# A change to a kernel

A Trainium2 kernel in Tile. Each change is traced through the code before it is run; then its result is given, and at the end why.

## The inputs

From the reference program:

~~~python
D_MODEL = 2048
BATCH = 1
SEQ = 512
DEPTH = 1
N_MIXERS = 4
HEAD_DIM = 64
N_HEADS = D_MODEL // HEAD_DIM
N_KV_HEADS = N_HEADS // 4
GQA_GROUP = N_HEADS // N_KV_HEADS
WINDOW = 128
Q_BLOCK = 128
DIFF_HEADS = D_MODEL // (2 * HEAD_DIM)
DIFF_V_DIM = 2 * HEAD_DIM
HGRN_HEAD_DIM = 128
HGRN_HEADS = D_MODEL // HGRN_HEAD_DIM
HGRN_CHUNK = 64
IDX_HEADS = 16
IDX_DIM = 64
TOPK_MAX = 256
D_FF = 5632
CONV_WIDTH = 3
NUM_BUCKETS = 32
MAX_DISTANCE = 128
RMS_EPS = 1e-6
N_SWA = len(range(0, DEPTH, N_MIXERS))
N_DIFF = len(range(1, DEPTH, N_MIXERS))
N_HGRN = len(range(2, DEPTH, N_MIXERS))
N_DSA = len(range(3, DEPTH, N_MIXERS))
SWA_SPLITS = (N_HEADS * HEAD_DIM, N_KV_HEADS * HEAD_DIM, N_KV_HEADS * HEAD_DIM)
SWA_IN = sum(SWA_SPLITS)
DIFF_SPLITS = (DIFF_HEADS * 2 * HEAD_DIM, DIFF_HEADS * 2 * HEAD_DIM, DIFF_HEADS * DIFF_V_DIM)
DIFF_IN = sum(DIFF_SPLITS)
HGRN_IN = 4 * HGRN_HEADS * HGRN_HEAD_DIM
DSA_IN = sum(DSA_SPLITS)
_drawn_inputs = setup_inputs
def setup_inputs(seed: int = 0) -> dict:
    key = jax.random.key(seed)
    ks = jax.random.split(key, 20)
    f32 = jnp.float32
    def dense(k, shape, fan_in):
        return jax.random.normal(k, shape, f32) * fan_in ** -0.5
    return {
        'x': jax.random.normal(ks[0], (BATCH, SEQ, D_MODEL), f32),
        'rel_bias_table': 0.3 * jax.random.normal(ks[1], (NUM_BUCKETS, N_HEADS), f32),
        'hgrn_lb_logits': 0.5 * jax.random.normal(ks[2], (DEPTH, HGRN_HEADS * HGRN_HEAD_DIM), f32),
        'norm_g': 1.0 + 0.02 * jax.random.normal(ks[3], (DEPTH, 4, D_MODEL), f32),
        'ffn_w_up': dense(ks[4], (DEPTH, D_MODEL, 2 * D_FF), D_MODEL),
        'ffn_conv': dense(ks[5], (DEPTH, CONV_WIDTH, 2 * D_FF), CONV_WIDTH),
        'ffn_w_down': dense(ks[6], (DEPTH, D_FF, D_MODEL), D_FF),
        'swa_w_in': dense(ks[7], (N_SWA, D_MODEL, SWA_IN), D_MODEL),
        'swa_w_out': dense(ks[8], (N_SWA, N_HEADS * HEAD_DIM, D_MODEL), N_HEADS * HEAD_DIM),
        'swa_sinks': 0.5 * jax.random.normal(ks[9], (N_SWA, N_HEADS), f32),
        'diff_w_in': dense(ks[10], (N_DIFF, D_MODEL, DIFF_IN), D_MODEL),
        'diff_w_out': dense(ks[11], (N_DIFF, DIFF_HEADS * DIFF_V_DIM, D_MODEL), DIFF_HEADS * DIFF_V_DIM),
        'diff_lambda': 0.1 * jax.random.normal(ks[12], (N_DIFF, 4, HEAD_DIM), f32),
        'diff_subln_g': 1.0 + 0.02 * jax.random.normal(ks[13], (N_DIFF, DIFF_V_DIM), f32),
        'hgrn_w_in': dense(ks[14], (N_HGRN, D_MODEL, HGRN_IN), D_MODEL),
        'hgrn_w_out': dense(ks[15], (N_HGRN, HGRN_HEADS * HGRN_HEAD_DIM, D_MODEL), HGRN_HEADS * HGRN_HEAD_DIM),
        'hgrn_norm_g': 1.0 + 0.02 * jax.random.normal(ks[16], (N_HGRN, HGRN_HEAD_DIM), f32),
        'dsa_w_in': dense(ks[17], (N_DSA, D_MODEL, DSA_IN), D_MODEL),
        'dsa_w_out': dense(ks[18], (N_DSA, N_HEADS * HEAD_DIM, D_MODEL), N_HEADS * HEAD_DIM),
    }
def setup_inputs(seed=0):
    import zlib
    import numpy as np
    out = dict(_drawn_inputs(seed))
    spreads = {}
    factors = {'swa_sinks': 4.139}
    for name, (base, spread) in spreads.items():
        noise = np.random.default_rng([zlib.crc32(name.encode()), seed]).standard_normal(out[name].shape)
        drawn = base * np.exp(spread * noise) if base else spread * noise
        out[name] = __import__('jax').numpy.asarray(drawn.astype(out[name].dtype))
    for name, factor in factors.items():
        out[name] = (out[name] * factor).astype(out[name].dtype)
    return out
~~~

## The kernel

This version passes the check below.

~~~python
import math
from contextlib import ExitStack
import numpy as np
import concourse.bass as bass
import concourse.tile as tile
from concourse import mybir
from concourse._compat import with_exitstack
from concourse.masks import make_identity
F32 = mybir.dt.float32
F32R = mybir.dt.float32r
AF = mybir.ActivationFunctionType
ALU = mybir.AluOpType
PSUM = bass.MemoryType.PSUM
DRAM = bass.MemoryType.DRAM
P = 128
D = 2048
S = 512
NT = S // P
KT = D // P
DFF = 5632
NF = DFF // P
HD = 64
NH = 32
NKV = 8
WIN = 128
NBUCK = 32
EPS = 1e-6
MASKED = -1.0e30
QH = P // 2
WK = P + QH
BLEN = 2 * P
FC = 4
ND = D // 512
@with_exitstack
def trunk(ctx, tc, xT, x, gcol, grow, table, onehot, masked, sinks, conv,
          wkv, wq, wo, wup, wdn, out):
    nc = tc.nc
    pool = lambda name, bufs, **kw: tc.tile_pool(name=name, bufs=bufs, **kw)
    const = ctx.enter_context(pool("const", 1))
    wraw = ctx.enter_context(pool("wraw", 2))
    wsp = ctx.enter_context(pool("wsp", 8))
    ps = ctx.enter_context(pool("ps", 1, space=PSUM))
    dr = ctx.enter_context(pool("dr", 1, space=DRAM))
    acts = ctx.enter_context(ExitStack())
    act = acts.enter_context(pool("act", 1))
    def bank(i):
        return ps.tile([P, 512], F32, name=f"b{i}", bufs=1)
    ah = act.tile([P, NT, KT, P], F32R, name="ah")
    al = act.tile([P, NT, KT, P], F32R, name="al")
    def split(hi, lo, src):
        nc.scalar.activation(hi, src, AF.Copy)
        nc.vector.tensor_tensor(lo, src, hi.bitcast(F32), ALU.subtract)
    def weights(dram, u):
        raw = wraw.tile([P, 1024], F32, name="raw")
        nc.sync.dma_start(raw, dram[u])
        hi = wsp.tile([P, 1024], F32R, name="wh")
        lo = wsp.tile([P, 1024], F32R, name="wl")
        split(hi, lo, raw)
        return hi, lo
    def mm(o, l, r, start, stop):
        tc.keep_in_program_order(nc.tensor.matmul(o, l, r, start=start, stop=stop))
    def flip(o, src):
        tc.keep_in_program_order(nc.tensor.transpose(o, src, ident))
    def prod(o, lhs, rhs, start, stop):
        (lh, ll), (rh, rl) = lhs, rhs
        mm(o, lh, rh, start, False)
        mm(o, lh, rl, False, False)
        mm(o, ll, rh, False, stop)
    def cols(w, k):
        return tuple(t[:, k * P:(k + 1) * P] for t in w)
    def wide(w, k):
        return tuple(t[:, k * 512:(k + 1) * 512] for t in w)
    def moving(kt, t0=0, t1=NT):
        return ah[:, t0:t1, kt, :], al[:, t0:t1, kt, :]
    def station(b, kt):
        return ah[:, b, kt, :], al[:, b, kt, :]
    def project(o, dram, u0):
        o3 = o.rearrange("p (a b) -> p a b", a=NT)
        for u in range(2):
            w = weights(dram, u0 + u)
            for k in range(8):
                kt = u * 8 + k
                prod(o3, cols(w, k), moving(kt), kt == 0, kt == KT - 1)
                yield
    def rstd(r, ss, n, work):
        v = work.tile([P, 4], F32, name="rs")
        nc.vector.tensor_scalar(v[:, 0:1], ss, 1.0 / n, EPS, ALU.mult, ALU.add)
        nc.scalar.activation(v[:, 1:2], v[:, 0:1], AF.Sqrt)
        nc.vector.reciprocal(v[:, 2:3], v[:, 1:2])
        nc.vector.scalar_tensor_tensor(v[:, 3:4], v[:, 2:3], v[:, 0:1], v[:, 2:3], ALU.mult, ALU.mult)
        nc.vector.tensor_scalar(v[:, 3:4], v[:, 3:4], -0.5, 1.5, ALU.mult, ALU.add)
        nc.vector.tensor_tensor(r, v[:, 2:3], v[:, 3:4], ALU.mult)
    gc = const.tile([P, KT], F32, name="gc")
    nc.scalar.dma_start(gc, gcol)
    ident = const.tile([P, P], F32, name="ident")
    make_identity(nc, ident)
    sink = const.tile([P, NKV, 2], F32, name="sink")
    cw = const.tile([P, 2 * NF, 3], F32, name="cw")
    od = dr.tile([3, 2, P, NT, 512], F32, name="od")
    ed = dr.tile([NH, BLEN], F32, name="ed")
    rd = dr.tile([NT, P], F32, name="rd")
    with ExitStack() as att:
        one = att.enter_context(pool("one", 1))
        rc = one.tile([P, NT], F32, name="rc")
        rb = one.tile([P, S], F32, name="rb")
        vs = one.tile([P, NT, NKV, P], F32R, name="vs")
        kn = one.tile([P, 4, S], F32, name="kn")
        pts = [one.tile([P, 2, 2, 2 * P], F32, name=f"pt{i}") for i in range(2)]
        with ExitStack() as ph:
            pa = ph.enter_context(pool("pa", 3))
            def token_half(b, h, ss):
                r = pa.tile([P, 1024], F32, name="xr")
                nc.sync.dma_start(r, x[b * P:(b + 1) * P, h * 1024:(h + 1) * 1024])
                nc.scalar.activation(r, r, AF.Square, accum_out=ss[:, h:h + 1])
                if h == 1:
                    nc.vector.tensor_tensor(ss[:, 0:1], ss[:, 0:1], ss[:, 1:2], ALU.add)
                    rstd(rc[:, b:b + 1], ss[:, 0:1], D, pa)
            def x_slice(kt, src):
                src = src.rearrange("p (a b) -> p a b", a=NT)
                nc.scalar.activation(ah[:, :, kt, :], src, AF.Copy, scale=gc[:, kt:kt + 1])
                nc.vector.scalar_tensor_tensor(al[:, :, kt, :], src, gc[:, kt:kt + 1],
                                               ah[:, :, kt, :].bitcast(F32), ALU.mult, ALU.subtract)
            r = pa.tile([P, 1024], F32, name="xr")
            oh, mk, tb = r[:NBUCK, :BLEN], r[:NH, BLEN:2 * BLEN], r[:NBUCK, 2 * BLEN:2 * BLEN + NH]
            nc.scalar.dma_start(tb, table)
            nc.scalar.dma_start(oh, onehot)
            nc.scalar.dma_start(mk, masked)
            pe = bank(7)
            mm(pe[:NH, :BLEN], tb, oh, True, True)
            nc.vector.tensor_tensor(mk, pe[:NH, :BLEN], mk, ALU.add)
            nc.scalar.dma_start(ed, mk)
            pkv = [bank(i) for i in range(8)]
            ss = None
            for kt in range(KT):
                if kt == 0:
                    for h in range(2):
                        r = pa.tile([P, 512], F32, name="xs")
                        nc.sync.dma_start(r, xT[:, h * 512:(h + 1) * 512])
                        if h == 0:
                            w = weights(wkv, 0)
                        x_slice(h, r)
                elif kt % 2 == 0:
                    r = pa.tile([P, 1024], F32, name="xr")
                    nc.sync.dma_start(r, xT[:, kt * 512:(kt + 2) * 512])
                    for h in range(2):
                        x_slice(kt + h, r[:, h * 512:(h + 1) * 512])
                if kt:
                    w = weights(wkv, kt)
                if kt == 1:
                    for e in range(2):
                        nc.scalar.dma_start(sink[e * HD:(e + 1) * HD],
                                            sinks[e:e + 1].to_broadcast([HD, 2 * NKV]).rearrange("p (j g) -> p j g", g=2))
                    nc.scalar.dma_start(cw, conv)
                if 4 <= kt < 12:
                    if kt % 2 == 0:
                        ss = pa.tile([P, 2], F32, name="ss")
                    token_half((kt - 4) // 2, kt % 2, ss)
                if kt == 12:
                    nc.scalar.dma_start(rd.rearrange("b p -> p b"), rc)
                    nc.scalar.dma_start(rb, rd.rearrange("b p -> (b p)")[None, :].to_broadcast([P, S]))
                for i in range(4):
                    o3 = pkv[i].rearrange("p (a b) -> p a b", a=NT)
                    prod(o3, cols(w, i), moving(kt), kt == 0, kt == KT - 1)
                for b in range(NT):
                    prod(pkv[4 + b], station(b, kt), wide(w, 1), kt == 0, kt == KT - 1)
            for i in range(4):
                nc.vector.tensor_tensor(kn[:, i, :], pkv[i], rb, ALU.mult)
        kvp = att.enter_context(pool("kvp", 2))
        sp = att.enter_context(pool("sp", 3))
        two = att.enter_context(pool("two", 2))
        small = att.enter_context(pool("small", 4))
        nc.gpsimd.memset(pts[0], 0.0)
        nc.gpsimd.memset(pts[1], 0.0)
        for b in range(NT):
            vn = two.tile([P, 512], F32, name="qn")
            nc.vector.tensor_scalar_mul(vn, pkv[4 + b], rc[:, b:b + 1])
            v4 = vn.rearrange("p (j e d) -> p j e d", e=2, d=HD)
            t4 = vs[:, b].rearrange("p (j e) (s d) -> p j e s d", e=2, s=2)
            for e in range(2):
                nc.scalar.activation(t4[:, :, e, e, :], v4[:, :, e, :], AF.Copy)
                nc.vector.tensor_tensor(t4[:, :, e, 1 - e, :], v4[:, :, e, :],
                                        t4[:, :, e, e, :].bitcast(F32), ALU.subtract)
        xk = {}
        bias = {}
        def keys(j):
            i, e = divmod(j, 2)
            a, b = slice(e * HD, (e + 1) * HD), slice((1 - e) * HD, (2 - e) * HD)
            t = kvp.tile([P, 2, S], F32R, name="xk")
            src = kn[a, i, :]
            nc.scalar.activation(t[a, e, :], src, AF.Copy)
            nc.scalar.activation(t[b, 1 - e, :], src, AF.Copy)
            hi = t[a, e, :].bitcast(F32)
            nc.vector.tensor_tensor(t[b, e, :], src, hi, ALU.subtract)
            nc.vector.tensor_tensor(t[a, 1 - e, :], src, hi, ALU.subtract)
            xk[j] = t
            bias[j] = two.tile([P, 2, WK], F32, name="bias")
            for e in range(2):
                nc.scalar.dma_start(bias[j][e * HD:(e + 1) * HD],
                                    bass.AP(tensor=ed.tensor, offset=ed.offset + (4 * j + e) * BLEN,
                                            ap=[[1, HD], [2 * BLEN, 2], [1, WK]]))
        sq = {}
        def proj_q(t):
            pq = bank(t % 2)
            yield from project(pq, wq, 2 * t)
            qn = two.tile([P, S], F32, name="qn")
            nc.vector.scalar_tensor_tensor(qn, pq, HD ** -0.5, rb, ALU.mult, ALU.mult)
            s2 = sp.tile([P, 2 * NT, 2, QH], F32R, name="sq")
            for e in range(2):
                a, b = slice(e * HD, (e + 1) * HD), slice((1 - e) * HD, (2 - e) * HD)
                src = qn[a].rearrange("p (b q) -> p b q", q=QH)
                nc.scalar.activation(s2[a, :, e, :], src, AF.Copy)
                nc.vector.tensor_tensor(s2[b, :, e, :], src, s2[a, :, e, :].bitcast(F32), ALU.subtract)
            sq[t] = s2
        o32 = {}
        class Unit:
            def __init__(self, u):
                self.u = u
                self.j, self.n = divmod(u, NT)
                self.pt = pts[u % 2]
                self.th = {}
            def span(self, s):
                if self.n:
                    return QH * s, WK
                return P, QH * (s + 1)
            def scores(self, s):
                j, n = self.j, self.n
                if s == 0:
                    self.st = small.tile([P, 4, 4], F32, name="st")
                st, pt = self.st, self.pt
                k0, nk = self.span(s)
                pc = bank(2 + (2 * self.u + s) % 3).rearrange("p (g k) -> p g k", g=2)
                for g in range(2):
                    q = sq[2 * j + g][:, 2 * n + s].rearrange("p e q -> p (e q)")
                    for v in range(2):
                        key = xk[j][:, v, (n - 1) * P + k0:(n - 1) * P + k0 + nk]
                        mm(pc[:, g, :nk], q, key, v == 0, v == 1)
                for g in range(2):
                    m = 2 * s + g
                    nc.vector.tensor_tensor_reduce(pt[:, s, g, k0:k0 + nk], pc[:, g, :nk],
                                                   bias[j][:, g, :nk][:, ::-1], 1.0,
                                                   sink[:, j, g:g + 1], ALU.add, ALU.max, st[:, 0, m:m + 1])
                if s == 0:
                    return
                nc.vector.tensor_scalar_mul(st[:, 1, :], st[:, 0, :], -1.0)
                for m in range(4):
                    k0, nk = self.span(m // 2)
                    p = pt[:, m // 2, m % 2, k0:k0 + nk]
                    nc.scalar.activation(p, p, AF.Exp, bias=st[:, 1, m:m + 1], accum_out=st[:, 2, m:m + 1])
                d3 = st[:, 3, :].rearrange("p (s g) -> p s g", s=2)
                nc.vector.tensor_tensor(d3, sink[:, j, None, :].to_broadcast([P, 2, 2]),
                                        st[:, 0, :].rearrange("p (s g) -> p s g", s=2), ALU.subtract)
                nc.scalar.activation(st[:, 3, :], st[:, 3, :], AF.Exp)
                nc.vector.tensor_tensor(st[:, 2, :], st[:, 2, :], st[:, 3, :], ALU.add)
                nc.vector.reciprocal(st[:, 2, :], st[:, 2, :])
                for m in range(4):
                    k0, nk = self.span(m // 2)
                    p = pt[:, m // 2, m % 2, k0:k0 + nk]
                    nc.vector.tensor_scalar_mul(p, p, st[:, 2, m:m + 1])
            def turn(self, c):
                if c == 0 and self.n == 0:
                    return
                pp = bank(5 + c)
                for m in range(4):
                    flip(pp[:, m * P:(m + 1) * P], self.pt[:, m // 2, m % 2, c * P:(c + 1) * P])
                th = two.tile([P, 512], F32R, name="th")
                tl = two.tile([P, 512], F32R, name="tl")
                split(th, tl, pp)
                self.th[c] = th, tl
            def values(self, c):
                j, n = self.j, self.n
                if c == 0 and n == 0:
                    return
                if c == 0 or n == 0:
                    self.po = bank(7)
                v = vs[:, n - 1 + c, j, :]
                for k in range(2):
                    mm(self.po, v, self.th[c][k], k == 0 and (c == 0 or n == 0), c == 1 and k == 1)
                if c == 0:
                    return
                i, e = divmod(j, 2)
                if e == 0:
                    o32[n] = two.tile([P, 512], F32, name="o32", bufs=4)
                o, po = o32[n], self.po
                a, b = slice(e * HD, (e + 1) * HD), slice((1 - e) * HD, (2 - e) * HD)
                nc.scalar.activation(o[a], po[b], AF.Copy)
                nc.vector.tensor_tensor(o[a], po[a], o[a], ALU.add)
                if e == 0:
                    return
                if i == 3:
                    hi, lo = ah[:, n, 12:16, :], al[:, n, 12:16, :]
                else:
                    hi = two.tile([P, 4, P], F32R, name="oh", bufs=1)
                    lo = two.tile([P, 4, P], F32R, name="ol", bufs=1)
                src = o.rearrange("p (s g q) -> p s g q", s=2, q=QH)
                split(hi.rearrange("p g (s q) -> p s g q", s=2), lo.rearrange("p g (s q) -> p s g q", s=2), src)
                if i < 3:
                    for v, t in enumerate((hi, lo)):
                        nc.sync.dma_start(od[i, v, :, n, :], t.bitcast(F32).rearrange("p g q -> p (g q)"))
        def reload(i):
            for v, t in enumerate((ah, al)):
                nc.sync.dma_start(t[:, :, 4 * i:4 * i + 4, :].bitcast(F32),
                                  od[i, v].rearrange("p n (g q) -> p n g q", g=4))
        d0 = {}
        uo = {}
        def first_out():
            for i in range(3):
                reload(i)
            for toks, bs in (((0, 1), (0, 1)), ((2, 3), (3, 4))):
                for b, k in zip(toks, bs):
                    d0[b] = bank(k)
                for u in range(6):
                    if u not in uo:
                        uo[u] = weights(wo, u)
                    for b in toks:
                        for k in range(2):
                            prod(d0[b], station(b, 2 * u + k), wide(uo[u], k), u + k == 0, False)
                            yield
        def fillers():
            for t in range(2, 16):
                yield from proj_q(t)
            yield from first_out()
        events = {}
        for u in range(NKV * NT):
            t = Unit(u)
            if t.n == 0 and u:
                events.setdefault(8 * u - 8, []).append((keys, t.j))
            for off, f, a in ((0, t.scores, 0), (1, t.scores, 1), (11, t.turn, 0), (12, t.turn, 1),
                              (17, t.values, 0), (18, t.values, 1)):
                events.setdefault(8 * u + off, []).append((f, a))
        keys(0)
        for t in range(2):
            for _ in proj_q(t):
                pass
        at = 0
        for _ in fillers():
            for f, a in events.pop(at, ()):
                f(a)
            at += 1
        for k in sorted(events):
            for f, a in events[k]:
                f(a)
    x2d = dr.tile([NT, P, D], F32, name="x2d")
    acc = ctx.enter_context(pool("acc", 1, side="right"))
    y = acc.tile([P, NT, D], F32, name="y")
    with ExitStack() as op:
        gp = op.enter_context(pool("gp", 1))
        xs = op.enter_context(pool("xs", 2))
        small = op.enter_context(pool("small2", 4))
        g1 = gp.tile([P, D], F32, name="g1")
        g2 = gp.tile([P, D], F32, name="g2")
        nc.scalar.dma_start(g1, grow[0:1, :].to_broadcast([P, D]))
        nc.scalar.dma_start(g2, grow[1:2, :].to_broadcast([P, D]))
        ss = gp.tile([P, NT, 4], F32, name="ssm")
        def evac_m(b, d, o):
            c = slice(d * 512, (d + 1) * 512)
            junk = xs.tile([P, 512], F32, name="junk")
            nc.scalar.activation(junk, o, AF.Square, accum_out=ss[:, b, d:d + 1])
            nc.vector.tensor_tensor(y[:, b, c], o, g1[:, c], ALU.mult)
        def finish_tok(b):
            s1 = small.tile([P, 4], F32, name="s1")
            nc.vector.tensor_reduce(s1[:, 0:1], ss[:, b, :], mybir.AxisListType.X, ALU.add)
            rstd(s1[:, 1:2], s1[:, 0:1], D, small)
            xt = xs.tile([P, D], F32, name="xt")
            nc.sync.dma_start(xt, x[b * P:(b + 1) * P, :])
            s2 = small.tile([P, 4], F32, name="s2")
            for h in range(2):
                c = slice(h * 1024, (h + 1) * 1024)
                nc.vector.scalar_tensor_tensor(y[:, b, c], y[:, b, c], s1[:, 1:2], xt[:, c], ALU.mult, ALU.add)
                nc.scalar.activation(xt[:, c], y[:, b, c], AF.Square, accum_out=s2[:, h:h + 1])
            nc.scalar.dma_start(x2d[b], y[:, b, :])
            nc.vector.tensor_tensor(s2[:, 2:3], s2[:, 0:1], s2[:, 1:2], ALU.add)
            rstd(s2[:, 3:4], s2[:, 2:3], D, small)
            for h in range(4):
                c = slice(h * 512, (h + 1) * 512)
                nc.vector.scalar_tensor_tensor(xt[:, c], y[:, b, c], s2[:, 3:4], g2[:, c], ALU.mult, ALU.mult)
            return xt
        def turn_tok(b, xt):
            for h in range(4):
                pp = bank(3 + h % 2)
                for k in range(4):
                    flip(pp[:, k * P:(k + 1) * P], xt[:, (4 * h + k) * P:(4 * h + k + 1) * P])
                d = (slice(None), b, slice(4 * h, 4 * h + 4))
                split(ah[d].rearrange("p a b -> p (a b)"), al[d].rearrange("p a b -> p (a b)"), pp)
        def oproj(d, o, us):
            for u in us:
                w = weights(wo, 8 * d + u)
                for b in range(NT):
                    for k in range(2):
                        kt = 2 * u + k
                        prod(o[b], station(b, kt), wide(w, k), kt == 0, kt == KT - 1)
            for b in range(NT):
                evac_m(b, d, o[b])
        oproj(0, d0, (6, 7))
        oproj(1, [bank(k) for k in (2, 5, 6, 7)], range(8))
        oproj(2, [bank(k) for k in (0, 1, 3, 4)], range(8))
        ws = [weights(wo, 24 + u) for u in range(8)]
        xn = {}
        for b, bk in enumerate((2, 5, 6, 7)):
            o = bank(bk)
            for kt in range(KT):
                prod(o, station(b, kt), wide(ws[kt // 2], kt % 2), kt == 0, kt == KT - 1)
                if kt == 12 and b > 1:
                    turn_tok(b - 2, xn[b - 2])
            evac_m(b, 3, o)
            xn[b] = finish_tok(b)
        wu = {(h, u): weights(wup, 2 * h + u) for h in range(4) for u in range(2)}
        o = [bank(k) for k in (0, 1, 2, 5)]
        def up_part(t0, hs):
            for h in hs:
                o3 = o[h].rearrange("p (a b) -> p a b", a=NT)[:, t0:t0 + 2, :]
                for kt in range(KT):
                    prod(o3, cols(wu[h, kt // 8], kt % 8), moving(kt, t0, t0 + 2), kt == 0, kt == KT - 1)
        up_part(0, (0, 1))
        turn_tok(2, xn[2])
        up_part(0, (2, 3))
        turn_tok(3, xn[3])
        up_part(2, range(4))
    ffs = ctx.enter_context(ExitStack())
    hp = ffs.enter_context(pool("hp", 6, side="right"))
    cp = ffs.enter_context(pool("cp", 2, side="right"))
    hs = {}
    def conv_half(o, f, half):
        c = cp.tile([P, S], F32, name=f"c{half}")
        w = cw[:, half * NF + f, :]
        nc.scalar.activation(c, o, AF.Copy, scale=w[:, 2:3])
        nc.vector.scalar_tensor_tensor(c[:, 1:], o[:, :S - 1], w[:, 1:2], c[:, 1:], ALU.mult, ALU.add)
        nc.vector.scalar_tensor_tensor(c[:, 2:], o[:, :S - 2], w[:, 0:1], c[:, 2:], ALU.mult, ALU.add)
        return c
    def gate(f, o):
        cg = conv_half(o[0], f, 0)
        nc.scalar.activation(cg, cg, AF.Silu)
        cv = conv_half(o[1], f, 1)
        nc.vector.tensor_tensor(cv, cg, cv, ALU.mult)
        h = hp.tile([P, 2, S], F32R, name="h")
        split(h[:, 0, :], h[:, 1, :], cv)
        hs[f] = h
    def up(f):
        o = [bank(k) for k in ((0, 1), (2, 5))[f % 2]]
        for half in range(2):
            for _ in project(o[half], wup, 4 * f + 2 * half):
                pass
        gate(f, o)
    cnt = [0]
    def down_group(c, b, d, ws):
        o = bank((3, 4, 6, 7)[cnt[0] % 4])
        cnt[0] += 1
        for k in range(FC):
            h = hs[FC * c + k]
            lhs = tuple(h[:, v, b * P:(b + 1) * P] for v in range(2))
            prod(o, lhs, wide(ws[k // 2], k % 2), k == 0, k == FC - 1)
        cs = slice(d * 512, (d + 1) * 512)
        if c == 0:
            nc.scalar.activation(y[:, b, cs], o, AF.Copy)
        else:
            nc.vector.tensor_tensor(y[:, b, cs], o, y[:, b, cs], ALU.add)
    def wd(c, d):
        return [weights(wdn, (c * ND + d) * 2 + u) for u in range(2)]
    def down(c):
        for d in range(ND):
            ws = wd(c, d)
            for b in range(NT):
                down_group(c, b, d, ws)
    NC = NF // FC
    gate(0, o[0:2])
    gate(1, o[2:4])
    up(2)
    up(3)
    for c in range(1, NC):
        up(FC * c)
        down(c - 1)
        for k in range(1, FC):
            up(FC * c + k)
    acts.close()
    fin = ctx.enter_context(pool("fin", 1))
    small = ctx.enter_context(pool("small3", 4))
    g3 = fin.tile([P, D], F32, name="g3")
    nc.scalar.dma_start(g3, grow[2:3, :].to_broadcast([P, D]))
    x2 = [fin.tile([P, D], F32, name=f"x2_{b}") for b in range(NT)]
    for b in range(NT):
        nc.sync.dma_start(x2[b], x2d[b])
    ws = [wd(NC - 1, d) for d in range(ND)]
    for b in range(NT):
        s1 = small.tile([P, 8], F32, name="s1")
        for d in range(ND):
            cs = slice(d * 512, (d + 1) * 512)
            down_group(NC - 1, b, d, ws[d])
            junk = fin.tile([P, 512], F32, name="junk", bufs=2)
            nc.scalar.activation(junk, y[:, b, cs], AF.Square, accum_out=s1[:, d:d + 1])
            nc.vector.tensor_tensor(y[:, b, cs], y[:, b, cs], g3[:, cs], ALU.mult)
        nc.vector.tensor_reduce(s1[:, 4:5], s1[:, 0:4], mybir.AxisListType.X, ALU.add)
        rstd(s1[:, 5:6], s1[:, 4:5], D, small)
        for h in range(2):
            c = slice(h * 1024, (h + 1) * 1024)
            nc.vector.scalar_tensor_tensor(x2[b][:, c], y[:, b, c], s1[:, 5:6], x2[b][:, c], ALU.mult, ALU.add)
            nc.sync.dma_start(out[b * P:(b + 1) * P, c], x2[b][:, c])
def _bucket_constants():
    m = np.arange(BLEN)
    dist = m - (QH - 1)
    n = np.maximum(dist, 0)
    exact = NBUCK // 2
    ratio = np.log(np.maximum(n, 1).astype(np.float32) / exact) / math.log(128 / exact)
    large = np.minimum(exact + (ratio * (NBUCK - exact)).astype(np.int32), NBUCK - 1)
    bucket = np.where(n < exact, n, large)
    live = (dist >= 0) & (dist < WIN)
    onehot = ((bucket[None, :] == np.arange(NBUCK)[:, None]) & live[None, :]).astype(np.float32)
    masked = np.broadcast_to(np.where(live, 0.0, MASKED).astype(np.float32), (NH, BLEN))
    return onehot, np.ascontiguousarray(masked)
def _stationary(w):
    k, n = w.shape
    return np.ascontiguousarray(w.reshape(2, 8, P, n // P, P).transpose(3, 0, 2, 1, 4)).reshape(n // P * 2, P, 1024)
def _moving(w, group):
    k, n = w.shape
    t = w.reshape(k // (group * P), group // 2, 2, P, n // 512, 512).transpose(0, 4, 1, 3, 2, 5)
    return np.ascontiguousarray(t).reshape(-1, P, 1024)
def _layout(x, rel_bias_table, norm_g, ffn_w_up, ffn_conv, ffn_w_down, swa_w_in, swa_w_out, swa_sinks):
    x = x[0]
    win = swa_w_in[0]
    up = ffn_w_up[0].reshape(D, 2, NF, P).transpose(0, 2, 1, 3).reshape(D, 2 * DFF)
    wo = swa_w_out[0].reshape(4, 2, 4, HD, D).transpose(0, 2, 1, 3, 4).reshape(D, D)
    onehot, masked = _bucket_constants()
    return {
        "xT": np.ascontiguousarray(x.T.reshape(KT, P, S).transpose(1, 0, 2)).reshape(P, KT * S),
        "x": np.ascontiguousarray(x),
        "gcol": np.ascontiguousarray(norm_g[0, 0].reshape(KT, P).T),
        "grow": np.ascontiguousarray(norm_g[0, 1:4]),
        "table": np.ascontiguousarray(rel_bias_table),
        "onehot": onehot,
        "masked": masked,
        "sinks": np.ascontiguousarray(swa_sinks[0].reshape(NH // 2, 2).T),
        "conv": np.ascontiguousarray(ffn_conv[0].reshape(3, 2 * NF, P).transpose(2, 1, 0)),
        "wkv": np.ascontiguousarray(win[:, D:].reshape(KT, P, 1024)),
        "wq": _stationary(win[:, :D]),
        "wo": _moving(wo, KT),
        "wup": _stationary(up),
        "wdn": _moving(ffn_w_down[0], FC),
    }
def kernel(x, rel_bias_table, hgrn_lb_logits, norm_g, ffn_w_up, ffn_conv, ffn_w_down,
           swa_w_in, swa_w_out, swa_sinks, diff_w_in, diff_w_out, diff_lambda, diff_subln_g,
           hgrn_w_in, hgrn_w_out, hgrn_norm_g, dsa_w_in, dsa_w_out):
    import concourse.bacc as bacc
    from concourse.bass_utils import run_bass_kernel_spmd
    arrays = _layout(*(np.asarray(a) for a in (x, rel_bias_table, norm_g, ffn_w_up, ffn_conv, ffn_w_down,
                                                swa_w_in, swa_w_out, swa_sinks)))
    nc = bacc.Bacc("TRN2", target_bir_lowering=False, num_devices=1, dynamic_dma_scratch_size=1024)
    args = [nc.dram_tensor(f"in_{n}", a.shape, mybir.dt.from_np(a.dtype), kind="ExternalInput").ap()
            for n, a in arrays.items()]
    args.append(nc.dram_tensor("out_0", (S, D), F32, kind="ExternalOutput").ap())
    with tile.TileContext(nc) as tc:
        trunk(tc, *args)
    r = run_bass_kernel_spmd(nc, [{f"in_{n}": a for n, a in arrays.items()}], core_ids=[0])
    return r.results[0]["out_0"].reshape(1, S, D)
~~~

## The check

Each version is built for the chip and then run in the instruction-level simulator with its race detector on. The run must end, and the outputs must be finite and agree with the reference within bounds. A version can fail by a data race, a semaphore race, a deadlock, NaN or inf, wrong values, a read of memory that it has not written, or a refusal by the build. The simulator fills memory that was never written with NaN and refuses most reads of bytes that still belong to an earlier tile. Tile gives a tile its slot at its first write; tiles of one tag take their slots in the order in which the code first writes them, while other ready work may be reordered; a deadlock over slots is found when the kernel is built.

## Change 1, to the kernel above

~~~diff
--- before.py
+++ after.py
@@ -323,10 +323,10 @@
         for u in range(NKV * NT):
             t = Unit(u)
             if t.n == 0 and u:
-                events.setdefault(8 * u - 8, []).append((keys, t.j))
+                events.setdefault(8 * u - 4, []).append((keys, t.j))
             for off, f, a in ((0, t.scores, 0), (1, t.scores, 1), (11, t.turn, 0), (12, t.turn, 1),
                               (17, t.values, 0), (18, t.values, 1)):
-                events.setdefault(8 * u + off, []).append((f, a))
+                events.setdefault(8 * u + 7 + off, []).append((f, a))
         keys(0)
         for t in range(2):
             for _ in proj_q(t):
~~~

### Trace

1. Hunk lines.
 - `keys` for unit u (u = 4j) moves from event 8u-8 to 8u-4. It touches tags `xk` and `bias` (2 buffers each).
 - `scores`, `turn` and `values` all gain 7. Scores now sit at 8u+7, turns at 8u+18 and 8u+19, values at 8u+24 and 8u+25. They touch banks 2 to 4, 5 and 6, 7, plus `sq`, `pts`, `o32`, `od` and the `ah`/`al` columns 12:16.

2. Event clock. `project` yields 2×8 = 16 times, so `proj_q(2..15)` gives yields 0 to 223. `first_out` yields 2×6×2×2 = 48 times, 224 to 271. Events at index `at` are emitted after the matmuls of that yield. The last event is 8·31+25 = 273; 272 and 273 fall to the `for k in sorted(events)` loop. Nothing is dropped.

3. Are keys and bias ready? For j=1 (u=4), `keys` is at 28, and unit 4 scores at 39. Unit 3 still scores at 31 with `xk[0]`, while `xk[1]` takes the second slot. For j=2, keys is at 60; `xk[0]` was last read at 31. For j=7, keys is at 220 and scores at 231; `xk[5]` was last read at 8·23+7 = 191. Two slots suffice.

4. Does `sq`, with 3 slots, survive the delay? `sq[t]` is written between events 16(t-1)-1 and 16(t-1). `sq[3]` is written just before event 32 and takes the slot of `sq[0]`, last read by unit 3 at 31. It fits by one event. `sq[2]`, before 16, takes a free slot. `sq[15]`, before 224, takes the slot of `sq[12]`, last read by unit 27 at 223. It fits again. `sq[14]`, before 208, takes that of `sq[11]`, last read by unit 23 at 191. Readiness: unit 4 at 39 needs `sq[2]` and `sq[3]`, both written by 32; unit 28 at 231 needs `sq[14]` and `sq[15]`, both written by 224.

5. Do the `od` reloads still follow the stores? `reload(2)` is emitted entering yield 224. The last store for i=2 comes from j=5, n=3, u=23, at 8·23+25 = 209. All stores precede the reload in code, so Tile records the dependence. The i=3 results start at unit 28, 8·28+25 = 249, after the last projection read at 223; `first_out` reads only kt 0 to 11. This place is sound.

6. The `pts` reuse distance is unchanged: turns of u are at 8u+18 and 8u+19, the scores of u+2 at 8u+23. Banks 5, 6 and 7 keep their relative spacing, and `first_out` does not use them.

7. Banks 3 and 4 are shared with `first_out`: `((2, 3), (3, 4))` gives `d0[2]` bank 3 and `d0[3]` bank 4. Each bank tag has `bufs=1`. The second group begins at yield 248: b=2 at 248 and 249, b=3 first written at 250. Both accumulators stay open, because `prod(..., u + k == 0, False)` is continued by `oproj(0, d0, (6, 7))` and read only in `evac_m`.

8. Which banks do the last scores use? `bank(2 + (2 * self.u + s) % 3)`. Unit 30: 60%3=0 gives bank 2, 61%3=1 gives bank 3, at event 247. That still precedes yield 248, so `d0[2]` merely waits for its reader. Unit 31: 62%3=2 gives bank 4, 63%3=0 gives bank 2, now at 8·31+7 = 255. Before the change it was 248, ahead of bank 4's first `d0[3]` write at 250.

9. Can unit 31's `b4` tile obtain its slot at 255? Same-tag tiles get slots in code order, so `d0[3]` takes `b4` at 250 and the score tile must wait for its release. The last accesses of `d0[3]` are the `oproj(0, ...)` matmuls for kt 12 to 15 and `evac_m(3, 0, ...)`. Those matmuls read `station(3, kt)` for kt 12 to 15, written by `hi, lo = ah[:, n, 12:16, :], al[:, n, 12:16, :]` in unit 31's `values(1)`, which needs unit 31's `turn` and `scores`. So scores(31,0) waits on the release of `d0[3]`, and that waits on scores(31,0).

10. Could reordering escape the cycle? The data dependence alone closes it, and `tc.keep_in_program_order` also holds the later `oproj` matmuls behind the score matmuls. The tag has one buffer, so there is no second slot. No engine assignment or timing matters.

11. Weighing: the keys, `sq`, `od` and `pts` places hold, with `sq` the tightest. The bank 4 cycle is certain on every schedule and precedes any simulated run, since slot deadlocks are found at build. The forecast is a deadlock over the single slot of `b4`, between the unit 31 score tile and `d0[3]`.

Verdict before the run: it deadlocks (chance of passing: 3 in 100).

### Result

The version deadlocked.

~~~text
DeadlockException: Deadlock detected!
Tile raw_3958 (needed by I-3959, InstDMACopy from kernel.py::55) is waiting for a slot of tag 'raw' (without tag= or offset=, a tile's tag is its name) of pool 'wraw' (bufs=2); all of that tag's slots are held by raw_3898, raw_3928.
Tile wh_3900 (needed by I-3902, InstActivation from kernel.py::51) is waiting for a slot of tag 'wh' (without tag= or offset=, a tile's tag is its name) of pool 'wsp' (bufs=8); all of that tag's slots are held by wh_3329, wh_3393, wh_3419, wh_3483, wh_3509, wh_3564, wh_3824, wh_3854.
Tile b3_3593 (needed by I-3594, InstMatmult from kernel.py::61) is waiting for a slot of tag 'b3' (without tag= or offset=, a tile's tag is its name) of pool 'ps' (bufs=1); all of that tag's slots are held by b3_3588.
If the tiles on a line above must be live at the same time, raise bufs= for their tag or give some of them another tag.
  line 548, in kernel: with tile.TileContext(nc) as tc:
~~~

## Trying a fix

The message stops a matmul, I-3594, whose tile b3_3593 waits while b3_3588 holds the only b3 slot. Step 8 put both of unit 30's scores at 247, but the tuple `(1, t.scores, 1)` puts the second at 8·30+7+1 = 248. Before it, `first_out` has made `d0[2]` on bank 3 and written it. `d0[2]` stays open until `evac_m`, behind matmuls that read `ah`/`al` columns 12:16 of token block 2, which come from unit 30's own scores. The added `7 +` set this off. Steps 8 and 9 describe the same cycle for unit 31, bank 4. The raw and wh waits belong to later weights held up behind it. A repair must keep units 30 and 31 off banks 3 and 4; bank 2 is free of `d0`, and the new offsets can stay.

~~~diff
--- before.py
+++ after.py
@@ -229,5 +229,5 @@
                 st, pt = self.st, self.pt
                 k0, nk = self.span(s)
-                pc = bank(2 + (2 * self.u + s) % 3).rearrange("p (g k) -> p g k", g=2)
+                pc = bank(2 + (2 * self.u + s) % (3 if self.u < NKV * NT - 2 else 1)).rearrange("p (g k) -> p g k", g=2)
                 for g in range(2):
                     q = sq[2 * j + g][:, 2 * n + s].rearrange("p e q -> p (e q)")
~~~

The last four score tiles all take bank 2, each released by reductions that precede the next in code. Unit 29 uses banks 3 and 4 at 239 and 240, before 248, so `d0[2]` and `d0[3]` wait only on finished work. `oproj(1, ...)` takes bank 2 after the scores. No space is added. The remaining risk is a later wait that the first hid, such as unit 31's values at 272 and 273; their banks and slots count out clean, so a pass is likely. Chance of passing: 91 in 100.

The patched version passed the check.

The run confirms that the build no longer deadlocks and that the values agree; the patched version was not run on a chip. The patch cures the fault and keeps every shifted event. It gives up the bank rotation for the last four score tiles. "A repair must keep units 30 and 31 off banks 3 and 4" is too strong: earlier events for unit 30, before `d0[2]`'s first write, would also let it use bank 3.

## Why change 1 failed

The rule comes from the check's text and the messages: first writes of one tag follow code order, and with one buffer the later tile waits until the earlier one is released. An accumulator whose release needs that later tile's result can never give the slot up. Before the change `scores(30,1)` sat at 241, and `scores(31,0)` at 248, ahead of `d0[3]`'s first write at 250.

On a chip. The build stops while the instructions are being ordered, so no program exists and nothing reaches a chip.

The trace in hindsight. The trace's forecast was right, but by a neighbouring pair. Step 9's bank 4 cycle (`scores(31,0)` at 255, `d0[3]` at 250) is real by the code, yet the message names b3. The patched version takes both score tiles to bank 2.

Step 8: "61%3=1 gives bank 3, at event 247. That still precedes yield 248" is false: the event is 248, after the yield's matmuls. "63%3=0 gives bank 2, now at 8·31+7 = 255" dates the second score tile of unit 31 one early too: it comes at 256.

Step 11: "between the unit 31 score tile and `d0[3]`" is false: the reported pair is unit 30's and `d0[2]`.

Second scores were dated one early. Step 3: "last read at 31" is 32, and "= 191" is 192. Step 4: "last read by unit 3 at 31" is 32, "at 223" is 224, and "at 191" is 192. "It fits by one event" is false: `sq[3]` and `sq[15]` are first written, in code order, before that last read. This is harmless, since those reads need no result of the waiting tile; the patched version passed with the same order.

To carry over. When events are shifted past the point where a long-lived accumulator takes the last free slot of its tag (with one buffer, the only one), date every tile of that tag, second half-steps included, against the accumulator's first write. Check whether the accumulator's release needs that later tile's result.
